# A change to a kernel

A Trainium2 kernel in Tile for eight cores. Each change is traced through the code before it is run; then its result is given, and at the end why.

## The inputs

From the reference program:

~~~python
D_MODEL = 1024
BATCH = 1
SEQ = 512
DEPTH = 1
GRID_W = 64
CTX_LEN = 256
EPS = 1e-6
N_MOD = 6
SGU_WIDTH = 1024
SGU_CHUNK = 128
SGU_GROUPS = 8
SGU_GROUP_DIM = SGU_WIDTH // SGU_GROUPS
GLA_HEADS = 4
GLA_KEY_DIM = D_MODEL // 2
GLA_VAL_DIM = D_MODEL
GLA_HEAD_K = GLA_KEY_DIM // GLA_HEADS
GLA_HEAD_V = GLA_VAL_DIM // GLA_HEADS
GLA_RANK = 16
GLA_GATE_NORMALIZER = 16.0
GLA_CHUNK = 64
D_FF = 2816
CONV_K = 3
IN_SPLITS = (SGU_WIDTH, SGU_WIDTH, GLA_KEY_DIM, GLA_VAL_DIM, D_MODEL, D_MODEL, GLA_KEY_DIM, GLA_VAL_DIM, 2 * GLA_RANK)
D_IN = sum(IN_SPLITS)
OFF_KVG = sum(IN_SPLITS[:6])
kernel_name = "hybrid_sgu_gla_convglu_prefix_dit"
_drawn_inputs = setup_float32
def setup_float32(seed: int = 0) -> dict:
    key = jax.random.key(0)
    ks = jax.random.split(key, 32)
    def nrm(k, shape, scale):
        return jax.random.normal(k, shape, jnp.float32) * scale
    def gain(k, shape):
        return 1.0 + nrm(k, shape, 0.1)
    D = D_MODEL
    return {
        "x": nrm(ks[0], (BATCH, SEQ, D), 1.0),
        "c": nrm(ks[1], (BATCH, D), 1.0),
        "ctx": nrm(ks[2], (BATCH, CTX_LEN, D), 1.0),
        "c_ctx": nrm(ks[3], (D,), 1.0),
        "w_ada": nrm(ks[4], (DEPTH, D, N_MOD * D), 0.5 * D ** -0.5),
        "b_ada": nrm(ks[5], (DEPTH, N_MOD * D), 0.01),
        "norm1_g": gain(ks[6], (DEPTH, D)),
        "norm2_g": gain(ks[7], (DEPTH, D)),
        "w_in": nrm(ks[8], (DEPTH, D, D_IN), D ** -0.5),
        "sgu_ln_g": gain(ks[9], (DEPTH, SGU_WIDTH)),
        "sgu_ln_b": nrm(ks[10], (DEPTH, SGU_WIDTH), 0.01),
        "sgu_w": nrm(ks[11], (DEPTH, SGU_GROUPS, SGU_CHUNK, SGU_CHUNK), 0.5 * SGU_CHUNK ** -0.5),
        "sgu_b": gain(ks[12], (DEPTH, SGU_GROUPS, SGU_CHUNK)),
        "gla_w2": nrm(ks[13], (DEPTH, 2, GLA_RANK, GLA_KEY_DIM), GLA_RANK ** -0.5),
        "gla_b2": nrm(ks[14], (DEPTH, 2, GLA_KEY_DIM), 0.1),
        "gla_norm_g": gain(ks[15], (DEPTH, GLA_VAL_DIM)),
        "w_br_a": nrm(ks[16], (DEPTH, SGU_WIDTH, D), SGU_WIDTH ** -0.5),
        "w_br_b": nrm(ks[17], (DEPTH, GLA_VAL_DIM, D), GLA_VAL_DIM ** -0.5),
        "w_o": nrm(ks[18], (DEPTH, D, D), D ** -0.5),
        "ffn_w_up": nrm(ks[19], (DEPTH, D, 2 * D_FF), D ** -0.5),
        "ffn_conv_w": nrm(ks[20], (DEPTH, CONV_K, CONV_K, D_FF), 1.0 / CONV_K),
        "ffn_conv_b": nrm(ks[21], (DEPTH, D_FF), 0.01),
        "ffn_w_down": nrm(ks[22], (DEPTH, D_FF, D), D_FF ** -0.5),
        "final_norm_g": gain(ks[23], (D,)),
    }
def setup_float32(seed=0):
    import zlib
    import numpy as np
    out = dict(_drawn_inputs(seed))
    spreads = {}
    factors = {'ctx': 4.032,
     'c_ctx': 6.136,
     'b_ada': 5.034,
     'sgu_ln_g': 8.0,
     'sgu_ln_b': 64.0,
     'sgu_b': 4.652,
     'gla_w2': 2.708,
     'gla_b2': 8.0,
     'gla_norm_g': 5.028,
     'ffn_conv_b': 31.983}
    for name, (base, spread) in spreads.items():
        noise = np.random.default_rng([zlib.crc32(name.encode()), seed]).standard_normal(out[name].shape)
        drawn = base * np.exp(spread * noise) if base else spread * noise
        out[name] = __import__('jax').numpy.asarray(drawn.astype(out[name].dtype))
    for name, factor in factors.items():
        out[name] = (out[name] * factor).astype(out[name].dtype)
    return out
def setup_inputs():
    return {k: jnp.asarray(v).astype(jnp.bfloat16) for k, v in setup_float32(0).items()}
~~~

## The kernel

This version passes the check below.

~~~python
from contextlib import ExitStack
from concourse import mybir
import concourse.bass as bass
BF = mybir.dt.bfloat16
F32 = mybir.dt.float32
I32 = mybir.dt.int32
AF = mybir.ActivationFunctionType
OP = mybir.AluOpType
AX = mybir.AxisListType
ET = mybir.EngineType
RG = [list(range(8))]
C8 = ("core_a", "core_b", "hbm")
EPS = 1e-6
PE0 = (7, 6, 0)
ALIAS = dict(th="hr0", gw="hr1", ca1="xs", ca2="xr", x1="junk", oall0="wba", oall1="wbb", h2r3="hc", h2r2="w_vs", h2r1="w_k", ca0="w_q", h2r0="hT", ysd0="hr0", ysd1="St", yrv0="wv", yrv1="hr1",
             x2="w_q", ge0="w_u", ge1="uT", x2q="kT", x2w="kd", ysd2="wg", yrv2="Eb", yrv3="Ei", ysd3="Ec")
def input_shard_spec():
    return {
        "x": (None, C8, None),
        "c": (None, C8),
        "ctx": (None, C8, None),
        "c_ctx": (C8,),
        "w_ada": (None, C8, None),
        "sgu_ln_g": (None, C8),
        "sgu_ln_b": (None, C8),
        "sgu_w": (None, C8, None, None),
        "sgu_b": (None, C8, None),
        "gla_w2": (None, "hbm", None, ("core_a", "core_b")),
        "gla_b2": (None, "hbm", ("core_a", "core_b")),
        "ffn_conv_w": (None, None, None, C8),
        "ffn_conv_b": (None, C8),
        "ffn_w_down": (None, C8, None),
    }
def kernel(tc, ins, outs):
    nc = tc.nc
    V, S, G, T = nc.vector, nc.scalar, nc.gpsimd, nc.tensor
    pid = nc.partition_id(engines=[ET.SP, ET.DVE])
    x, ctx = ins["x"], ins["ctx"]
    SYNC = mybir.DependencyInfo(mybir.DependencyClass.Sync, mybir.DependencyReason.DATA)
    with tc.sbuf_pool(name="sb", bufs=1) as sb, ExitStack() as es:
        es.enter_context(tc.manual_schedule(engines={ET.PE, ET.DVE, ET.Activation, ET.Pool}))
        pst = es.enter_context(ExitStack())
        pp = [pst.enter_context(tc.psum_pool(name="psA", bufs=4))]
        psv = pst.enter_context(ExitStack())
        pV = psv.enter_context(tc.psum_pool(name="psV", bufs=4))
        def psum(name, shape=(128, 512), dt=F32):
            return pp[0].tile(list(shape), dt, name=name, tag="ps")
        def t_(name, shape, dt=BF):
            return sb.tile(list(shape), dt, name=name, tag=ALIAS.get(name, name))
        class Exchange:
            def __init__(self, items):
                self.items = items
                self.cm = tc.collective(replica_groups=RG, shared_outs=[r for r, _, _ in items], sems=len(items))
                self.cc = self.cm.__enter__()
                self.sems, self.incs = list(self.cc.sems), []
            def send(self):
                r, s, k = self.items[len(self.incs)]
                pat = dict(rearrange="R P S F -> S P R F") if k == "a2a" else dict(repeat="R p f -> S p R f")
                self.incs.append(self.cc.remote_dma_broadcast_einops(r, s, remote_sem=self.sems[len(self.incs)], **pat))
            def close(self):
                while len(self.incs) < len(self.items):
                    self.send()
                for (r, _, _), m, i in zip(self.items, self.sems, self.incs):
                    self.cc.wait_inc(m, i, acquire=[r])
                self.cm.__exit__(None, None, None)
        def xch(items):
            Exchange(items).close()
        def newton(name, src, scale, shape, fill=lambda i: None):
            xx, y, t, w = [t_(f"{name}_{q}", shape, F32) for q in "xytw"]
            V.tensor_scalar(out=xx[:], in0=src, scalar1=scale, scalar2=EPS, op0=OP.mult, op1=OP.add)
            V.tensor_scalar(out=y[:].bitcast(I32), in0=xx[:].bitcast(I32), scalar1=-0.5, scalar2=1597463007.0, op0=OP.mult, op1=OP.add)
            fill(1)
            V.tensor_tensor(out=t[:], in0=y[:], in1=y[:], op=OP.mult)
            fill(2)
            V.tensor_tensor(out=w[:], in0=t[:], in1=xx[:], op=OP.mult)
            V.tensor_scalar(out=t[:], in0=w[:], scalar1=0.375, scalar2=-1.25, op0=OP.mult, op1=OP.add)
            V.tensor_tensor(out=w[:], in0=t[:], in1=w[:], op=OP.mult)
            V.scalar_tensor_tensor(out=y[:], in0=w[:], scalar=1.875, in1=y[:], op0=OP.add, op1=OP.mult)
            return y
        def rsqrt(name, src, n, shape):
            xx, y = t_(f"{name}_x", shape, F32), t_(f"{name}_y", shape, F32)
            V.tensor_scalar(out=xx[:], in0=src, scalar1=n * EPS, scalar2=None, op0=OP.add)
            G.tensor_tensor(out=y[:], in0=xx[:], in1=mhalf[0:shape[0], 0:shape[1]], op=OP.pow)
            return y
        lds = []
        def ld(out, in_, w=4, after=None):
            i = nc.sync.dma_start(out=out, in_=in_)
            if after is not None:
                tc.add_manual_dep(i.ins, after.ins.name, SYNC, reason="behind the row exchange")
            if w and len(lds) >= w:
                tc.add_manual_dep(i.ins, lds[-w].ins.name, SYNC, reason="load window")
            lds.append(i)
        xr = t_("xr", [96, 1024])
        cc2 = t_("cc2", [128, 2])
        vr = t_("vr", [56, 128])
        dum = t_("dum", [128, 1], F32)
        V.memset(dum[:], 0.0)
        mhalf = t_("mhalf", [128, 64], F32)
        V.memset(mhalf[:], -0.5)
        ld(xr[0:64, :], x[0])
        nc.scalar.dma_start(out=xr[64:96, :], in_=ctx[0])
        S.activation(dum[:], dum[:], AF.Tanh)
        nc.sync.dma_start(out=cc2[:, 0:1], in_=ins["c"].rearrange("o p -> p o"))
        nc.gpsimd.dma_start(out=cc2[:, 1:2], in_=ins["c_ctx"].rearrange("(p o) -> p o", o=1))
        wada = t_("wada", [128, 6144])
        ld(wada[:, 0:2048], ins["w_ada"][0][:, 0:2048], 0)
        win = ins["w_in"][0].rearrange("(k p) n -> p k n", p=128)
        wv = t_("wv", [128, 8, 272])
        ld(wv[:, :, 256:272], win[:, :, bass.ds((pid % 2) * 16 + 7168, 16)], 0)
        for h in range(2):
            ld(wv[:, 4 * h:4 * h + 4, 0:256], win[:, 4 * h:4 * h + 4, bass.ds((pid // 2) * 256 + 6144, 256)], 0)
        wk, wq, wu, wvs = [t_("w_" + n, [128, 8, 128]) for n in ("k", "q", "u", "vs")]
        h128 = (pid // 2) * 128
        w2 = t_("w2", [17, 128])
        nc.gpsimd.dma_start(out=vr[0:48, :], in_=ins["b_ada"].rearrange("o (r p) -> (o r) p", p=128))
        nc.gpsimd.dma_start(out=vr[48:56, :], in_=ins["norm1_g"].rearrange("o (r p) -> (o r) p", p=128))
        wg = t_("wg", [128, 8, 384])
        ident, ones, BD = [t_(n, [128, 128]) for n in ("ident", "ones", "BD")]
        mU, mL, mSU, mSL = [t_(n, [128, 128]) for n in ("mU", "mL", "mSU", "mSL")]
        V.memset(ones[:], 1.0)
        for m, op, c in ((ident, OP.is_equal, -1), (mU, OP.is_ge, 1), (mL, OP.is_ge, -1), (mSU, OP.is_gt, 1), (mSL, OP.is_gt, -1)):
            G.affine_select(out=m[:], in_=ones[:], pattern=[[c, 128]], compare_op=op, fill=0.0, base=0, channel_multiplier=-c)
        wu_zero = t_("wu_zero", [128, 512])
        V.memset(wu_zero[:], 0.0)
        fl8 = t_("fl8", [128, 8], F32)
        fl = t_("fl", [128, 2], F32)
        V.memset(fl8[:, 0::2], 0.0)
        V.memset(fl8[:, 1::2], 1.0)
        V.memset(BD[:], 0.0)
        V.memset(BD[0:64, 0:64], 1.0)
        V.memset(BD[64:128, 64:128], 1.0)
        gcol = t_("gcol", [128, 48], F32)
        V.memset(gcol[:, 8:32], 0.0)
        V.memset(gcol[:, 32:48], 0.5)
        V.tensor_copy(out=fl[:, 0:1], in_=fl8[:, bass.ds(pid, 1)])
        V.tensor_scalar(out=fl[:, 1:2], in0=fl[:, 0:1], scalar1=-1.0, scalar2=1.0, op0=OP.mult, op1=OP.add)
        vz = [t_(f"vz{i}", [128, 4, 256]) for i in range(2)]
        V.memset(vz[0][64:128], 0.0)
        V.memset(vz[1][0:64], 0.0)
        lrT = t_("lrT", [17, 6, 128])
        apad = [t_(f"apad{j}", [128, 10, 66]) for j in range(3)]
        TC = t_("TC", [128, 2, 128])
        tmp = t_("tmp", [128, 128])
        mc = t_("mc", [128, 2, 256])
        def blend(out, a, b):
            V.tensor_tensor(out=tmp[:], in0=b[:], in1=a[:], op=OP.subtract)
            V.scalar_tensor_tensor(out=out, in0=tmp[:], scalar=fl[:, 0:1], in1=a[:], op0=OP.mult, op1=OP.add)
        mS = t_("mS", [128, 1, 64])
        def masks():
            blend(TC[:, 0, :], mU, mL)
            V.tensor_tensor(out=TC[:, 0, :], in0=TC[:, 0, :], in1=BD[:], op=OP.mult)
            V.tensor_tensor(out=TC[:, 1, :], in0=BD[:], in1=TC[:, 0, :], op=OP.subtract)
        def masks_c():
            blend(mc[:, 0, 0:128], mSL, mSU)
            V.tensor_copy(out=mc[:, 1, 128:256], in_=mc[:, 0, 0:128])
            V.tensor_scalar(out=mc[:, 0, 128:256], in0=ones[:], scalar1=fl[:, 0:1], scalar2=None, op0=OP.mult)
            V.tensor_scalar(out=mc[:, 1, 0:128], in0=ones[:], scalar1=fl[:, 1:2], scalar2=None, op0=OP.mult)
            for h in (0, 64):
                V.tensor_copy(out=mS[h:h + 64, 0, :], in_=TC[h:h + 64, 0, h:h + 64])
        junk = t_("junk", [128, 1024])
        ss1 = t_("ss1", [96, 1], F32)
        S.activation(junk[0:96, :], xr[:], AF.Square, accum_out=ss1[:])
        sc_e = t_("sc_e", [128, 2], F32)
        S.activation(sc_e[:], cc2[:], AF.Tanh, scale=0.5)
        ad1 = t_("ad1", [128, 32], F32)
        ad1r = t_("ad1r", [128, 8, 32], F32)
        hs = t_("hs", [128, 2, 384])
        hr = [t_(f"hr{h}", [128, 8, 384]) for h in range(2)]
        X1 = Exchange([(ad1r[:], ad1[:], "ag"), (hr[0][:], hs[:, 0, :], "ag"), (hr[1][:], hs[:, 1, :], "ag")])
        rv = rsqrt("rv", ss1[:], 1024, [96, 1])
        V.tensor_scalar(out=sc_e[:], in0=sc_e[:], scalar1=0.5, scalar2=0.5, op0=OP.mult, op1=OP.add)
        scb = t_("scb", [128, 2])
        V.tensor_tensor(out=scb[:], in0=sc_e[:], in1=cc2[:], op=OP.mult)
        ad_p = psum("ad_p", [128, 16, 2])
        for j in range(16):
            T.matmul(ad_p[:, j, :], lhsT=wada[:, j * 128:(j + 1) * 128], rhs=scb[:], start=True, stop=True)
        xs = t_("xs", [96, 1024])
        xs_p = [psum(f"xs_p{h}", [128, 4, 64], BF) for h in range(2)]
        xc_p = [pV.tile([128, 4, 32], BF, name=f"xc_p{h}", tag="pv") for h in range(2)]
        for h in range(2):
            V.tensor_scalar(out=xs[:, h * 512:h * 512 + 512], in0=xr[:, h * 512:h * 512 + 512], scalar1=rv[:], scalar2=32.0, op0=OP.mult, op1=OP.mult)
            if h == 1:
                V.tensor_copy(out=ad1[:], in_=ad_p[:].rearrange("p a b -> p (a b)"))
            for k in range(4):
                T.transpose(xs_p[h][:, k, :], xs[0:64, (4 * h + k) * 128:(4 * h + k + 1) * 128], ident[0:64, 0:64])
            for k in range(4):
                T.transpose(xc_p[h][:, k, :], xs[64:96, (4 * h + k) * 128:(4 * h + k + 1) * 128], ident[64:96, 64:96])
        for h in range(2):
            V.tensor_copy(out=hs[:, h, 0:256].rearrange("p (k c) -> p k c", k=4), in_=xs_p[h][:])
            hcopy = S.copy(out=hs[:, h, 256:384].rearrange("p (k c) -> p k c", k=4), in_=xc_p[h][:])
        X1.close()
        nc.gpsimd.dma_start(out=w2[0:16, :], in_=ins["gla_w2"][0, 0])
        nc.gpsimd.dma_start(out=w2[16:17, :], in_=ins["gla_b2"][0])
        vr2 = t_("vr2", [26, 128])
        nc.gpsimd.dma_start(out=vr2[0:8, :], in_=ins["norm2_g"].rearrange("o (r p) -> (o r) p", p=128))
        nc.gpsimd.dma_start(out=vr2[8:16, :], in_=ins["final_norm_g"].rearrange("(r p) -> r p", p=128))
        nc.gpsimd.dma_start(out=vr2[16:24, :], in_=ins["gla_norm_g"].rearrange("o (r p) -> (o r) p", p=128))
        nc.gpsimd.dma_start(out=vr2[24:25, :], in_=ins["sgu_ln_g"][:, :])
        nc.gpsimd.dma_start(out=vr2[25:26, :], in_=ins["sgu_ln_b"][:, :])
        sw = t_("sw", [128, 128])
        nc.gpsimd.dma_start(out=sw[:], in_=ins["sgu_w"][0, 0])
        bB = t_("bB", [128, 128])
        nc.gpsimd.dma_start(out=bB[:], in_=ins["sgu_ln_b"][0].partition_broadcast(128))
        bsB = t_("bsB", [128, 128])
        nc.gpsimd.dma_start(out=bsB[:], in_=ins["sgu_b"][0, 0].partition_broadcast(128))
        cwr = t_("cwr", [10, 352])
        nc.gpsimd.dma_start(out=cwr[0:9, :], in_=ins["ffn_conv_w"][0].rearrange("a b c -> (a b) c"))
        nc.gpsimd.dma_start(out=cwr[9:10, :], in_=ins["ffn_conv_b"][:, :])
        for wt, base in ((wk, 5632), (wq, 2048), (wvs, 1024), (wu, 0)):
            off = (h128 if base in (2048, 5632) else pid * 128) + base
            for h in range(2):
                ld(wt[:, 4 * h:4 * h + 4], win[:, 4 * h:4 * h + 4, bass.ds(off, 128)], 3, hcopy)
        for k in range(0, 8, 2):
            ld(wg[:, k:k + 2], win[:, k:k + 2, bass.ds(pid * 384 + 2560, 384)])
        for h in range(4):
            ld(wada[:, 2048 + 1024 * h:3072 + 1024 * h], ins["w_ada"][0][:, 2048 + 1024 * h:3072 + 1024 * h])
        wba, wbb, wo = [t_(n, [128, 8, 1024]) for n in ("wba", "wbb", "wo")]
        wos = ins["w_o"][0].rearrange("(k p) n -> p k n", p=128)
        for wt, nm in ((wba, "w_br_a"), (wbb, "w_br_b")):
            src = ins[nm][0].rearrange("(k p) n -> p k n", p=128)
            for k in range(8):
                ld(wt[:, k], src[:, k])
        for k in range(4):
            ld(wo[:, k], wos[:, k])
        wup = t_("wup", [128, 8, 704])
        wdn = t_("wdn", [128, 3, 1024])
        def late_loads(after):
            for k in range(4, 8):
                ld(wo[:, k], wos[:, k], 3, after)
            wus = ins["ffn_w_up"][0].rearrange("(k p) n -> p k n", p=128)
            p352 = pid * 352
            for k in range(0, 8, 2):
                for a in range(2):
                    ld(wup[:, k:k + 2, 352 * a:352 * a + 352], wus[:, k:k + 2, bass.ds(p352 + 2816 * a, 352)])
            for j in range(3):
                n = 128 if j < 2 else 96
                ld(wdn[0:n, j], ins["ffn_w_down"][0][128 * j:128 * j + n])
        v1_p = psum("v1_p", [128, 56], BF)
        T.transpose(v1_p[:], vr[0:56, :], ident[0:56, 0:56])
        vT = t_("vT", [128, 82], F32)
        V.tensor_copy(out=vT[:, 0:56], in_=v1_p[:])
        bada, n1g, n2g, fng = vT[:, 0:48], vT[:, 48:56], vT[:, 56:64], vT[:, 64:72]
        glg, sgg = vT[:, 72:80], vT[:, 80:81]
        def warm(name, lhsT, n):
            p = psum(name)
            for _ in range(n):
                T.matmul(p[:], lhsT=lhsT, rhs=wu_zero[:], start=True, stop=True)
        warm("warm1", hs[:, 1, 0:128], 7)
        m1 = t_("m1", [128, 16, 2], F32)
        V.tensor_reduce(out=m1[:].rearrange("p a b -> p (a b)"), in_=ad1r[:].rearrange("p r f -> p f r"), axis=AX.X, op=OP.add)
        V.tensor_tensor(out=m1[:], in0=m1[:], in1=bada[:, 0:16].unsqueeze(2).to_broadcast([128, 16, 2]), op=OP.add)
        gs = t_("gs", [128, 8, 2], F32)
        V.scalar_tensor_tensor(out=gs[:], in0=m1[:, 8:16, :], scalar=1.0, in1=n1g.unsqueeze(2).to_broadcast([128, 8, 2]), op0=OP.add, op1=OP.mult)
        hT = t_("hT", [128, 8, 8, 64])
        hc = t_("hc", [128, 8, 8, 32])
        for k in range(8):
            src = hr[k // 4]
            j = k % 4
            V.tensor_scalar(out=hT[:, k], in0=src[:, :, j * 64:j * 64 + 64], scalar1=gs[:, k, 0:1], scalar2=m1[:, k, 0:1], op0=OP.mult, op1=OP.add)
            S.activation(hc[:, k], src[:, :, 256 + j * 32:288 + j * 32], AF.Identity, scale=gs[:, k, 1:2], bias=m1[:, k, 1:2])
        V.memset(lrT[:], 1.0)
        for j in range(3):
            V.memset(apad[j][:], 0.0)
        hTf = hT[:].rearrange("p k r c -> p k (r c)")
        hcf = hc[:].rearrange("p k r c -> p k (r c)")
        def rows(t, k):
            return hTf[:, k, t * 128:(t + 1) * 128] if t < 4 else hcf[:, k, (t - 4) * 128:(t - 3) * 128]
        def projT(name, w, rhs, n):
            p = psum(name)
            for k in range(8):
                T.matmul(p[:, 0:n], lhsT=w[:, k, :], rhs=rhs[:, k, :], start=(k == 0), stop=(k == 7))
            return p
        vcx = t_("vcx", [128, 2, 256])
        lr = t_("lr", [128, 6, 16])
        bigp = lambda name, shape: pV.tile(shape, F32, name=name, tag="pv")
        v_p = [bigp(f"v_p{t}", [128, 272])[:] for t in range(4)] + [psum(f"v_p{t}", [128, 272])[:] for t in (4, 5)]
        def val(t, ks):
            for k in ks:
                T.matmul(v_p[t], lhsT=rows(t, k), rhs=wv[:, k, :], start=(k == 0), stop=(k == 7))
        for k in range(7):
            for t in range(4):
                val(t, (k,))
        for t in range(4):
            val(t, (7,))
            V.tensor_copy(out=lr[:, t, :], in_=v_p[t][:, 256:272])
        for t in range(4):
            for i in range(2):
                V.tensor_copy(out=vz[i][64 * i:64 * i + 64, t, :], in_=v_p[t][64 * i:64 * i + 64, 0:256])
        for t in range(4, 6):
            val(t, range(8))
            S.copy(out=lr[:, t, :], in_=v_p[t][:, 256:272])
            S.copy(out=vcx[:, t - 4, :], in_=v_p[t][:, 0:256])
        masks()
        kT = t_("kT", [128, 8, 64])
        kTf = kT[:].rearrange("p n c -> p (n c)")
        kc = t_("kc", [128, 256])
        sp = t_("sp", [128, 6, 128])
        def lr_t(ts):
            p = psum(f"lr_p{ts[0]}", [16, len(ts), 128], BF)
            for i, t in enumerate(ts):
                T.transpose(p[:, i, :], lr[:, t, :], ident[:])
            S.copy(out=lrT[0:16, ts[0]:ts[-1] + 1, :], in_=p[:])
        def decay(ts):
            p = psum(f"z_p{ts[0]}", [128, len(ts), 128])
            for i, t in enumerate(ts):
                T.matmul(p[:, i, :], lhsT=lrT[:, t, :], rhs=w2[:], start=True, stop=True)
            S.activation(sp[:, ts[0]:ts[-1] + 1, :], p[:], AF.Softplus, scale=-1.0)
        lr_t(range(4))
        p = projT("k_p", wk, hTf, 512)
        V.tensor_copy(out=kTf, in_=p[:])
        lr_t(range(4, 6))
        decay(range(4))
        masks_c()
        p = projT("kc_p", wk, hcf, 256)
        V.tensor_copy(out=kc[:], in_=p[:, 0:256])
        decay(range(4, 6))
        mi_p = psum("mi_p", [128, 184], BF)
        v2_p, cw_p, swT_p = mi_p[:, 0:26], mi_p[:, 26:56].rearrange("p (j q) -> p j q", j=3), mi_p[:, 56:184]
        T.transpose(v2_p, vr2[:], ident[0:26, 0:26])
        cw = t_("cw", [128, 3, 10], F32)
        for j in range(3):
            n = 128 if j < 2 else 96
            T.transpose(cw_p[0:n, j, :], cwr[:, j * 128:j * 128 + n], ident[0:10, 0:10])
        T.transpose(swT_p, sw[:], ident[:])
        q_p, d_p = bigp("q_p", [128, 512])[:], bigp("d_p", [128, 264])
        b_p, c_p = bigp("b_p", [128, 4, 128]), bigp("c_p", [128, 4, 128])
        for t in range(4):
            T.matmul(c_p[:, t, :], lhsT=sp[:, t, :], rhs=TC[:, 1, :], start=True, stop=True)
        for t in range(4):
            T.matmul(b_p[:, t, :], lhsT=sp[:, t, :], rhs=TC[:, 0, :], start=True, stop=True)
        for t in range(2):
            T.matmul(d_p[:, 8:264], lhsT=sp[:, 4 + t, :], rhs=mc[:, t, :], start=(t == 0), stop=(t == 1))
        for t in range(4):
            T.matmul(d_p[:, 2 * t:2 * t + 2], lhsT=sp[:, t, :], rhs=BD[:, 0:128:64], start=True, stop=True)
        for k in range(8):
            T.matmul(q_p, lhsT=wq[:, k, :], rhs=hTf[:, k, :], start=(k == 0), stop=(k == 7))
        V.tensor_copy(out=vT[:, 56:82], in_=v2_p)
        V.tensor_copy(out=cw[:, 0:2, :], in_=cw_p[:, 0:2, :])
        V.tensor_copy(out=cw[0:96, 2, :], in_=cw_p[0:96, 2, :])
        swT = t_("swT", [128, 128])
        V.tensor_copy(out=swT[:], in_=swT_p)
        V.tensor_scalar(out=gcol[:, 0:8], in0=glg, scalar1=8.0, scalar2=None, op0=OP.mult)
        V.tensor_scalar(out=fng, in0=fng, scalar1=32.0, scalar2=None, op0=OP.mult)
        gsel = t_("gsel", [128, 6], F32)
        V.tensor_copy(out=gsel[:, 0:3], in_=gcol[:, bass.ds(pid * 3, 3)])
        V.tensor_copy(out=gsel[:, 3:6], in_=gcol[:, bass.ds(pid * 3 + 24, 3)])
        dg = [t_(f"dg{j}", [128, max(9 - PE0[j], 1), 128]) for j in range(3)]
        def diag(j):
            n = 128 if j < 2 else 96
            for q in range(PE0[j], 9):
                V.tensor_scalar(out=dg[j][0:n, q - PE0[j], 0:n], in0=ident[0:n, 0:n], scalar1=cw[0:n, j, q:q + 1], scalar2=None, op0=OP.mult)
        diag(0)
        diag(1)
        i16 = 1.0 / 16
        Eb, Ei, Ec = [t_(n, [128, 512]) for n in ("Eb", "Ei", "Ec")]
        dec = t_("dec", [128, 8], F32)
        Ex = t_("Ex", [128, 256])
        bf = b_p[:].rearrange("p t c -> p (t c)")
        S.activation(Ec[:], c_p[:].rearrange("p t c -> p (t c)"), AF.Exp, scale=-i16)
        S.activation(Ex[:], d_p[:, 8:264], AF.Exp, scale=-i16)
        S.activation(dec[:], d_p[:, 0:8], AF.Exp, scale=-i16)
        S.activation(Eb[:], bf, AF.Exp, scale=-i16)
        S.activation(Ei[:], bf, AF.Exp, scale=i16)
        qd, ki, kd = [t_(n, [128, 8, 64]) for n in ("qd", "ki", "kd")]
        kcd = t_("kcd", [128, 256])
        V.tensor_tensor(out=kd[:].rearrange("p n c -> p (n c)"), in0=kTf, in1=Ec[:], op=OP.mult)
        V.tensor_tensor(out=kcd[:], in0=kc[:], in1=Ex[:], op=OP.mult)
        ex_p = psum("ex_p", [128, 128])
        T.matmul(ex_p[:], lhsT=bB[:], rhs=swT[:], start=True, stop=True)
        extra = t_("extra", [128, 1, 128], F32)
        V.tensor_tensor(out=extra[:, 0, :], in0=ex_p[:], in1=bsB[:], op=OP.add)
        kp, kp2 = psum("kdr_p", [128, 4, 128], BF), psum("kcr_p", [128, 2, 128], BF)
        vs_p = []
        kdf = kd[:].rearrange("p n c -> p (n c)")
        for t in range(4):
            T.transpose(kp[:, t, :], kdf[:, t * 128:(t + 1) * 128], ident[:])
        for t in range(2):
            T.transpose(kp2[:, t, :], kcd[:, t * 128:(t + 1) * 128], ident[:])
        def vs_mm(ts):
            vs_p.append(psum(f"vs_p{ts[0]}", [128, 2, 128]))
            for t in ts:
                for k in range(8):
                    T.matmul(vs_p[-1][:, t % 2, :], lhsT=rows(t, k), rhs=wvs[:, k, :], start=(k == 0), stop=(k == 7))
        vs_mm(range(2))
        V.scalar_tensor_tensor(out=qd[:].rearrange("p n c -> p (n c)"), in0=q_p, scalar=128.0 ** -0.5, in1=Eb[:], op0=OP.mult, op1=OP.mult)
        kr = t_("kr", [128, 6, 128])
        V.tensor_copy(out=kr[:, 4:6], in_=kp2[:])
        V.tensor_copy(out=kr[:, 0:4], in_=kp[:])
        St = t_("St", [128, 8, 256])
        uc_p = psum("uc_p", [128, 256])
        for t in range(2):
            T.matmul(uc_p[:], lhsT=kr[:, 4 + t, :], rhs=vcx[:, t, :], start=(t == 0), stop=(t == 1))
        psv.close()
        pU = pst.enter_context(tc.psum_pool(name="psU", bufs=1, reuse_waits="tile"))
        U = pU.tile([128, 8, 256], F32, name="U", tag="U")
        for n in range(8):
            T.matmul(U[:, n, :], lhsT=kr[:, n // 2, :], rhs=vz[n % 2][:, n // 2, :], start=True, stop=True)
        vs_mm(range(2, 4))
        V.tensor_tensor(out=ki[:].rearrange("p n c -> p (n c)"), in0=kTf, in1=Ei[:], op=OP.mult)
        vsg = t_("vsg", [128, 4, 128])
        st = t_("st", [128, 8], F32)
        for i in range(4):
            S.activation(vsg[:, i, :], vs_p[i // 2][:, i % 2, :], AF.Gelu, accum_out=st[:, i:i + 1])
            S.activation(junk[:, 0:128], vsg[:, i, :], AF.Square, accum_out=st[:, 4 + i:5 + i])
        str_ = t_("str", [128, 8, 8], F32)
        xch([(str_[:], st[:], "ag")])
        u_p = projT("u_p", wu, hTf, 512)
        uT = t_("uT", [128, 512])
        S.activation(uT[:], u_p[:], AF.Gelu)
        sc_p = psum("sc_p", [128, 4, 64])
        for n in range(8):
            h = (n % 2) * 64
            T.matmul(sc_p[h:h + 64, n // 2, :], lhsT=ki[:, n, :], rhs=qd[:, n, :], start=True, stop=True)
        par = pid % 2
        slot = [par * (7 - t) + (1 - par) * t for t in range(8)]
        V.tensor_copy(out=St[:, bass.ds(slot[0], 1), :], in_=uc_p[:].unsqueeze(1))
        for t in range(7):
            s0, s1 = slot[t], slot[t + 1]
            V.scalar_tensor_tensor(out=St[:, bass.ds(s1, 1), :], in0=St[:, bass.ds(s0, 1), :], scalar=dec[:, bass.ds(s0, 1)],
                                   in1=U[:, bass.ds(s0, 1), :], op0=OP.mult, op1=OP.add)
        sm = t_("sm", [128, 4, 64])
        V.tensor_tensor(out=sm[:], in0=sc_p[:], in1=mS[:].to_broadcast([128, 4, 64]), op=OP.mult)
        gsd = t_("gsd", [128, 8, 3, 64])
        th, gw = t_("th", [128, 3, 512]), t_("gw", [128, 3, 512])
        def gate_mm(j, p, ks):
            for k in ks:
                T.matmul(p[:], lhsT=wg[:, k, j * 128:(j + 1) * 128], rhs=hTf[:, k, :], start=(k == 0), stop=(k == 7))
        def gate_act(j, p):
            S.activation(th[:, j, :], p[:], AF.Tanh, scale=0.5)
            S.activation(gw[:, j, :], p[:], AF.Identity, scale=gsel[:, j:j + 1], bias=gsel[:, 3 + j:4 + j])
        def gate_out(j):
            return V.scalar_tensor_tensor(out=gsd[:, :, j, :], in0=th[:, j, :].rearrange("p (r c) -> p r c", r=8), scalar=1.0,
                                   in1=gw[:, j, :].rearrange("p (r c) -> p r c", r=8), op0=OP.add, op1=OP.mult)
        f3 = lambda t: t[:].rearrange("p s a b -> p s (a b)")
        osd = t_("osd", [128, 8, 2, 64])
        orv = t_("orv", [128, 8, 2, 64])
        aT = t_("aT", [128, 8, 64])
        arv = t_("arv", [128, 8, 64])
        XA = Exchange([(f3(orv), f3(osd), "a2a"), (arv[:], aT[:], "a2a")])
        g_p0 = psum("g_p0")
        gate_mm(0, g_p0, range(4))
        for vt in range(2):
            op_ = psum(f"o_p{vt}", [128, 8, 64])
            vs_ = slice(vt * 128, vt * 128 + 128)
            for n in range(8):
                T.matmul(op_[:, n, :], lhsT=vz[n % 2][:, n // 2, vs_], rhs=sm[:, n // 2, :], start=True, stop=False)
                T.matmul(op_[:, n, :], lhsT=St[:, n, vs_], rhs=qd[:, n, :], start=False, stop=True)
            S.copy(out=osd[:, :, vt, :], in_=op_[:])
        XA.send()
        gate_mm(0, g_p0, range(4, 8))
        gate_act(0, g_p0)
        stt = t_("stt", [128, 8], F32)
        V.tensor_reduce(out=stt[:], in_=str_[:].rearrange("p r f -> p f r"), axis=AX.X, op=OP.add)
        V.tensor_scalar(out=stt[:], in0=stt[:], scalar1=1.0 / 1024, scalar2=None, op0=OP.mult)
        var = t_("var", [128, 4], F32)
        V.tensor_tensor(out=var[:], in0=stt[:, 0:4], in1=stt[:, 0:4], op=OP.mult)
        V.tensor_tensor(out=var[:], in0=stt[:, 4:8], in1=var[:], op=OP.subtract)
        rl = rsqrt("rl", var[:], 1, [128, 4])
        vh = t_("vh", [128, 4, 128])
        for t in range(4):
            V.tensor_scalar(out=vh[:, t, :], in0=vsg[:, t, :], scalar1=stt[:, t:t + 1], scalar2=rl[:, t:t + 1], op0=OP.subtract, op1=OP.mult)
        g_p1 = psum("g_p1")
        gate_mm(1, g_p1, range(4))
        s_p = psum("s_p", [128, 4, 128])
        for t in range(4):
            T.matmul(s_p[:, t, :], lhsT=vh[:, t, :], rhs=swT[:], start=True, stop=True)
        gate_mm(1, g_p1, range(4, 8))
        gate_act(1, g_p1)
        o8 = t_("o8", [128, 4, 2, 64])
        ov = orv[:].rearrange("p (h d) t c -> p h d t c", d=2)
        osq = t_("osq", [128, 4, 2, 64])
        sf = t_("sf", [128, 4, 128])
        V.scalar_tensor_tensor(out=sf[:], in0=s_p[:], scalar=sgg, in1=extra[:].to_broadcast([128, 4, 128]), op0=OP.mult, op1=OP.add)
        V.tensor_tensor(out=aT[:].rearrange("p r c -> p (r c)"), in0=sf[:].rearrange("p t c -> p (t c)"), in1=uT[:], op=OP.mult)
        XA.close()
        V.tensor_tensor(out=o8[:], in0=ov[:, :, 0], in1=ov[:, :, 1], op=OP.add)
        V.tensor_tensor(out=osq[:], in0=o8[:], in1=o8[:], op=OP.mult)
        gate_out(0)
        gate_out(1)
        pst.close()
        pp[0] = es.enter_context(tc.psum_pool(name="psC", bufs=8, reuse_waits="tile"))
        for i in range(4):
            psum(f"skip{i}")
        def gate_half(h):
            r4, sl = slice(4 * h, 4 * h + 4), slice(256 * h, 256 * h + 256)
            return V.scalar_tensor_tensor(out=gsd[:, r4, 2, :], in0=th[:, 2, sl].rearrange("p (r c) -> p r c", r=4), scalar=1.0,
                                          in1=gw[:, 2, sl].rearrange("p (r c) -> p r c", r=4), op0=OP.add, op1=OP.mult)
        g_p2 = [psum(f"g_p2{i}", [128, 256]) for i in range(2)]
        def g2_half(i):
            sl = slice(256 * i, 256 * i + 256)
            for k in range(8):
                T.matmul(g_p2[i][:], lhsT=wg[:, k, 256:384], rhs=hTf[:, k, sl], start=(k == 0), stop=(k == 7))
            S.activation(th[:, 2, sl], g_p2[i][:], AF.Tanh, scale=0.5)
            S.activation(gw[:, 2, sl], g_p2[i][:], AF.Identity, scale=gsel[:, 2:3], bias=gsel[:, 5:6])
        g2_half(0)
        g2_half(1)
        ssr_p = psum("ssr_p", [64, 4])
        for h in range(4):
            for t in range(2):
                T.matmul(ssr_p[:, h:h + 1], lhsT=osq[:, h, t, :], rhs=ones[:, 0:1], start=(t == 0), stop=(t == 1))
        xr_p = psum("xr_p", [128, 8, 64], BF)
        for k in range(8):
            T.transpose(xr_p[:, k, :], xr[0:64, k * 128:(k + 1) * 128], ident[0:64, 0:64])
        pA = psum("pA", [128, 8, 64])
        def own(p, w, r, ms=range(8), m0=0):
            for m in ms:
                for k in range(8):
                    T.matmul(p[:, m - m0, :], lhsT=w[:, k, m * 128:(m + 1) * 128], rhs=r[:, k, :], start=(k == 0), stop=(k == 7))
        ro = rsqrt("ro", ssr_p[:], 256, [64, 4])
        gate_half(0)
        late_loads(gate_half(1))
        grv = t_("grv", [128, 8, 3, 64])
        gates = grv[:].rearrange("p r t c -> p (r t) c")
        ad2 = t_("ad2", [128, 32], F32)
        ad2r = t_("ad2r", [128, 8, 32], F32)
        XG = Exchange([(f3(grv), f3(gsd), "a2a"), (ad2r[:], ad2[:], "ag")])
        XG.send()
        dro = t_("dro", [64, 4, 64])
        V.tensor_tensor(out=dro[:], in0=ident[0:64, 0:64].unsqueeze(1).to_broadcast([64, 4, 64]), in1=ro[:].unsqueeze(2).to_broadcast([64, 4, 64]), op=OP.mult)
        own(pA, wba, arv, range(2))
        ad2_p = psum("ad2_p", [128, 32])
        for j in range(32):
            T.matmul(ad2_p[:, j:j + 1], lhsT=wada[:, 2048 + j * 128:2048 + (j + 1) * 128], rhs=scb[:, 0:1], start=True, stop=True)
        S.copy(out=ad2[:], in_=ad2_p[:])
        own(pA, wba, arv, range(2, 3))
        rb_p = psum("rb_p", [128, 4, 1, 64])
        T.matmul(rb_p[:].rearrange("p h o c -> p (h o c)"), lhsT=ones[0:64, :], rhs=dro[:].rearrange("p h c -> p (h c)"), start=True, stop=True)
        own(pA, wba, arv, range(3, 8))
        XG.close()
        og = t_("og", [128, 4, 2, 64])
        V.tensor_tensor(out=og[:], in0=o8[:], in1=rb_p[:].to_broadcast([128, 4, 2, 64]), op=OP.mult)
        xT = t_("xT", [128, 8, 64])
        S.copy(out=xT[:], in_=xr_p[:])
        on = t_("on", [128, 8, 64])
        V.tensor_tensor(out=on[:], in0=og[:].rearrange("p h t c -> p (h t) c"), in1=gates[:, 0:8], op=OP.mult)
        tA, mg = t_("tA", [128, 8, 64]), t_("mg", [128, 8, 64])
        V.tensor_tensor(out=tA[:], in0=pA[:], in1=gates[:, 8:16], op=OP.mult)
        M3 = ((0, 3), (3, 6), (6, 8))
        for i, (a, b) in enumerate(M3):
            sl = slice(a, b)
            pB = psum(f"pB{i}", [128, b - a, 64])
            own(pB, wbb, on, range(a, b), a)
            V.tensor_tensor(out=mg[:, sl], in0=pB[:], in1=gates[:, 16 + a:16 + b], op=OP.mult)
            V.tensor_tensor(out=mg[:, sl], in0=mg[:, sl], in1=tA[:, sl], op=OP.add)
        m2 = t_("m2", [128, 32], F32)
        V.tensor_reduce(out=m2[:], in_=ad2r[:].rearrange("p r f -> p f r"), axis=AX.X, op=OP.add)
        V.tensor_tensor(out=m2[:], in0=m2[:], in1=bada[:, 16:48], op=OP.add)
        g1, sh2, sc2, g2 = [m2[:, 8 * i:8 * i + 8] for i in range(4)]
        gs2 = t_("gs2", [128, 8], F32)
        ones32 = t_("ones32", [64, 128], F32)
        V.memset(ones32[:], 32.0)
        V.scalar_tensor_tensor(out=gs2[:], in0=sc2, scalar=1.0, in1=n2g, op0=OP.add, op1=OP.mult)
        x1 = t_("x1", [128, 8, 64], F32)
        x1g = t_("x1g", [128, 8, 64])
        n2q = t_("n2q", [128, 8, 64])
        n2p = psum("n2p", [64, 1])
        HP = ((0, 1), (1, 3), (3, 5), (5, 8))
        h2 = [t_(f"h2{i}", [128, b - a, 64]) for i, (a, b) in enumerate(HP)]
        h2r = [t_(f"h2r{i}", [128, 8, (b - a) * 64]) for i, (a, b) in enumerate(HP)]
        for a, b in M3:
            sl, w = slice(a, b), b - a
            pY = psum(f"pY{a}", [128, w, 64])
            own(pY, wo, mg, range(a, b), a)
            for m in range(a, b):
                V.scalar_tensor_tensor(out=x1[:, m], in0=pY[:, m - a], scalar=g1[:, m:m + 1], in1=xT[:, m], op0=OP.mult, op1=OP.add)
            S.activation(n2q[:, sl], x1[:, sl], AF.Square)
            for m in range(a, b):
                S.activation(x1g[:, m], x1[:, m], AF.Copy, scale=gs2[:, m:m + 1])
        for k in range(8):
            T.matmul(n2p[:], lhsT=n2q[:, k, :], rhs=ones[:, 0:1], start=(k == 0), stop=(k == 7))
        warm("warm2", ident[:], 5)
        rn = rsqrt("rn", n2p[:], 1024, [64, 1])
        drn = t_("drn", [64, 64], F32)
        V.tensor_scalar(out=drn[:], in0=ident[0:64, 0:64], scalar1=rn[:], scalar2=None, op0=OP.mult)
        rn2 = psum("rn2", [128, 64])
        T.matmul(rn2[:], lhsT=ones32[:], rhs=drn[:], start=True, stop=True)
        warm("warm4", ident[:], 4)
        for i, (a, b) in enumerate(HP):
            V.tensor_tensor(out=h2[i][:], in0=x1g[:, a:b], in1=rn2[:].unsqueeze(1).to_broadcast([128, b - a, 64]), op=OP.mult)
            V.tensor_tensor(out=h2[i][:], in0=h2[i][:], in1=sh2[:, a:b].unsqueeze(2).to_broadcast([128, b - a, 64]), op=OP.add)
        f2 = lambda t: t[:].rearrange("p k c -> p (k c)")
        xch([(h2r[i][:], f2(h2[i]), "ag") for i in range(4)])
        diag(2)
        h2v = [h2r[i][:].rearrange("p r (k c) -> p k r c", c=64) for i in range(4)]
        gsn = t_("gsn", [128, 3, 512])
        late, up = [], {}
        def up_mm(j, i):
            n = 128 if j < 2 else 96
            k0, k1 = HP[i]
            for a, p in enumerate(up[j]):
                for k in range(k0, k1):
                    T.matmul(p[0:n, :], lhsT=wup[:, k, 352 * a + j * 128:352 * a + j * 128 + n], rhs=h2v[i][:, k - k0], start=(k == 0), stop=(k == 7))
        def flush():
            while late:
                late.pop(0)()
        for j in range(3):
            n = 128 if j < 2 else 96
            if j == 0:
                up[0] = psum("up_a0"), psum("up_v0")
                up_mm(0, 0)
                up[1] = psum("up_a1"), psum("up_v1")
                up_mm(1, 0)
            elif j == 2:
                up[2] = psum("up_a2"), psum("up_v2")
                up_mm(2, 0)
            for i in range(1, 4):
                up_mm(j, i)
            pa, pv = up[j]
            S.copy(out=apad[j][0:n, 1:9, 1:65], in_=pa[0:n, :].rearrange("p (r c) -> p r c", r=8))
            tap = lambda q: apad[j][0:n, q // 3:q // 3 + 8, q % 3:q % 3 + 64]
            if PE0[j] < 9:
                pc = psum(f"cv{j}")
                for q in range(PE0[j], 9):
                    T.matmul(pc[0:n, :], lhsT=dg[j][0:n, q - PE0[j], 0:n], rhs=tap(q), start=(q == PE0[j]), stop=(q == 8))
            if PE0[j]:
                ca = t_(f"ca{j}", [128, 8, 64], F32)
                V.tensor_scalar(out=ca[0:n], in0=tap(0), scalar1=cw[0:n, j, 0:1], scalar2=None, op0=OP.mult)
                for q in range(1, PE0[j]):
                    V.scalar_tensor_tensor(out=ca[0:n], in0=tap(q), scalar=cw[0:n, j, q:q + 1], in1=ca[0:n], op0=OP.mult, op1=OP.add)
                    if q == 2:
                        flush()
                if PE0[j] < 9:
                    V.tensor_tensor(out=ca[0:n], in0=ca[0:n], in1=pc[0:n, :].rearrange("p (r c) -> p r c", r=8), op=OP.add)
                conv = ca[0:n].rearrange("p r c -> p (r c)")
            else:
                conv = pc[0:n, :]
            if not PE0[j]:
                flush()
            def mulv(j=j, n=n, pv=pv, conv=conv):
                ge = t_(f"ge{j}", [128, 512])
                S.activation(ge[0:n, :], conv, AF.Gelu, bias=cw[0:n, j, 9:10])
                V.tensor_tensor(out=gsn[0:n, j, :], in0=pv[0:n, :], in1=ge[0:n, :], op=OP.mult)
            late.append(mulv)
        flush()
        PC = ((0, 4), (4, 6), (6, 7), (7, 8))
        ysd = [t_(f"ysd{i}", [128, 8, b - a, 64]) for i, (a, b) in enumerate(PC)]
        yrv = [t_(f"yrv{i}", [128, 8, (b - a) * 64]) for i, (a, b) in enumerate(PC)]
        XY = Exchange([(yrv[i][:], f3(ysd[i]), "a2a") for i in range(len(PC))])
        for i, (a, b) in enumerate(PC):
            hv = 2 if i == 3 else 1
            r = 8 // hv
            dn = {(m, h): psum(f"dn{m}{h}", [128, r, 64]) for m in range(a, b) for h in range(hv)}
            for j, (m, h) in [(j, d) for j in range(2) for d in dn] + [(2, d) for d in dn]:
                n = 128 if j < 2 else 96
                T.matmul(dn[m, h][:].rearrange("p r c -> p (r c)"), lhsT=wdn[0:n, j, m * 128:(m + 1) * 128],
                         rhs=gsn[0:n, j, h * 256:h * 256 + r * 64], start=(j == 0), stop=(j == 2))
            for (m, h), p in dn.items():
                o = ysd[i][:, h * 4:h * 4 + r, m - a, :]
                if (m + h) % 2 == (i == 3):
                    S.activation(o, p[:], AF.Copy, scale=g2[:, m:m + 1])
                else:
                    V.tensor_scalar(out=o, in0=p[:], scalar1=g2[:, m:m + 1], scalar2=None, op0=OP.mult)
            XY.send()
        XY.close()
        x2 = t_("x2", [128, 8, 64], F32)
        x2q, x2w = t_("x2q", [128, 8, 64]), t_("x2w", [128, 8, 64])
        of_p = [psum(f"of_p{h}", [64, 4, 128], BF) for h in range(2)]
        fs_p = psum("fs_p", [64, 1])
        def fin(a, b):
            for k in range(a, b):
                if k == 7:
                    T.matmul(fs_p[:], lhsT=x2q[:, k, :], rhs=ones[:, 0:1], start=False, stop=True)
                T.transpose(of_p[k // 4][:, k % 4, :], x2w[:, k, :], ident[:])
                if k < 7:
                    T.matmul(fs_p[:], lhsT=x2q[:, k, :], rhs=ones[:, 0:1], start=(k == 0), stop=False)
        for i, (a, b) in enumerate(PC):
            sl, w = slice(a, b), b - a
            p2 = psum(f"p2{i}", [128, w, 64])
            for r in range(8):
                T.matmul(p2[:].rearrange("p m c -> p (m c)"), lhsT=ident[:], rhs=yrv[i][:, r, :], start=(r == 0), stop=(r == 7))
            V.tensor_tensor(out=x2[:, sl], in0=p2[:], in1=x1[:, sl], op=OP.add)
            S.activation(x2q[:, sl], x2[:, sl], AF.Square)
            V.tensor_tensor(out=x2w[:, sl], in0=x2[:, sl], in1=fng[:, sl].unsqueeze(2).to_broadcast([128, w, 64]), op=OP.mult)
        fin(0, 8)
        rf = rsqrt("rf", fs_p[:], 1024, [64, 1])
        ofr = [t_(f"ofr{h}", [64, 512]) for h in range(2)]
        oall = [t_(f"oall{h}", [64, 8, 512]) for h in range(2)]
        ofv = [of_p[h][:].rearrange("p k c -> p (k c)") for h in range(2)]
        V.tensor_scalar(out=ofr[0][:], in0=ofv[0], scalar1=rf[:], scalar2=None, op0=OP.mult)
        S.activation(ofr[1][:], ofv[1], AF.Copy, scale=rf[:])
        xch([(oall[h][:], ofr[h][:], "ag") for h in range(2)])
        ov_ = outs[0][0].rearrange("(r p) f -> p r f", p=64)
        for h in range(2):
            nc.sync.dma_start(out=ov_[:, :, h * 512:h * 512 + 512], in_=oall[h][:])
~~~

## The check

Each version is built for the chip and then run in the instruction-level simulator with its race detector on. The run must end, and the outputs must be finite and agree with the reference within bounds. A version can fail by a data race, a semaphore race, a deadlock, NaN or inf, wrong values, a read of memory that it has not written, or a refusal by the build. The simulator fills memory that was never written with NaN and refuses most reads of bytes that still belong to an earlier tile. Tile gives a tile its slot at its first write; tiles of one tag take their slots in the order in which the code first writes them, while other ready work may be reordered; a deadlock over slots is found when the kernel is built.

## Change 1, to the kernel above

~~~diff
--- before.py
+++ after.py
@@ -1,6 +1,8 @@
 from contextlib import ExitStack
 from concourse import mybir
 import concourse.bass as bass
+from concourse.libnrt import PhysicalAddress, physical_to_logical_core_id
+from concourse.replica_groups import get_dma_mask_from_physical
 BF = mybir.dt.bfloat16
 F32 = mybir.dt.float32
 I32 = mybir.dt.int32
@@ -12,7 +14,7 @@
 C8 = ("core_a", "core_b", "hbm")
 EPS = 1e-6
 PE0 = (7, 6, 0)
-ALIAS = dict(th="hr0", gw="hr1", ca1="xs", ca2="xr", x1="junk", oall0="wba", oall1="wbb", h2r3="hc", h2r2="w_vs", h2r1="w_k", ca0="w_q", h2r0="hT", ysd0="hr0", ysd1="St", yrv0="wv", yrv1="hr1",
+ALIAS = dict(th="hr0", gw="hr1", ca1="xs", ca2="xr", x1="junk", oall="wba", ofr="wbb", h2r3="hc", h2r2="w_vs", h2r1="w_k", ca0="w_q", h2r0="hT", ysd0="hr0", ysd1="St", yrv0="wv", yrv1="hr1",
              x2="w_q", ge0="w_u", ge1="uT", x2q="kT", x2w="kd", ysd2="wg", yrv2="Eb", yrv3="Ei", ysd3="Ec")
 def input_shard_spec():
     return {
@@ -564,17 +566,16 @@
             for m in range(a, b):
                 V.scalar_tensor_tensor(out=x1[:, m], in0=pY[:, m - a], scalar=g1[:, m:m + 1], in1=xT[:, m], op0=OP.mult, op1=OP.add)
             S.activation(n2q[:, sl], x1[:, sl], AF.Square)
-            for m in range(a, b):
-                S.activation(x1g[:, m], x1[:, m], AF.Copy, scale=gs2[:, m:m + 1])
         for k in range(8):
             T.matmul(n2p[:], lhsT=n2q[:, k, :], rhs=ones[:, 0:1], start=(k == 0), stop=(k == 7))
-        warm("warm2", ident[:], 5)
+        warm("warm2", ident[:], 4)
         rn = rsqrt("rn", n2p[:], 1024, [64, 1])
+        V.tensor_tensor(out=x1g[:], in0=x1[:], in1=gs2[:].unsqueeze(2).to_broadcast([128, 8, 64]), op=OP.mult)
         drn = t_("drn", [64, 64], F32)
         V.tensor_scalar(out=drn[:], in0=ident[0:64, 0:64], scalar1=rn[:], scalar2=None, op0=OP.mult)
         rn2 = psum("rn2", [128, 64])
         T.matmul(rn2[:], lhsT=ones32[:], rhs=drn[:], start=True, stop=True)
-        warm("warm4", ident[:], 4)
+        warm("warm4", ident[:], 6)
         for i, (a, b) in enumerate(HP):
             V.tensor_tensor(out=h2[i][:], in0=x1g[:, a:b], in1=rn2[:].unsqueeze(1).to_broadcast([128, b - a, 64]), op=OP.mult)
             V.tensor_tensor(out=h2[i][:], in0=h2[i][:], in1=sh2[:, a:b].unsqueeze(2).to_broadcast([128, b - a, 64]), op=OP.add)
@@ -663,6 +664,8 @@
                 T.transpose(of_p[k // 4][:, k % 4, :], x2w[:, k, :], ident[:])
                 if k < 7:
                     T.matmul(fs_p[:], lhsT=x2q[:, k, :], rhs=ones[:, 0:1], start=(k == 0), stop=False)
+        def weigh(a, b):
+            V.tensor_tensor(out=x2w[:, a:b], in0=x2[:, a:b], in1=fng[:, a:b].unsqueeze(2).to_broadcast([128, b - a, 64]), op=OP.mult)
         for i, (a, b) in enumerate(PC):
             sl, w = slice(a, b), b - a
             p2 = psum(f"p2{i}", [128, w, 64])
@@ -670,15 +673,29 @@
                 T.matmul(p2[:].rearrange("p m c -> p (m c)"), lhsT=ident[:], rhs=yrv[i][:, r, :], start=(r == 0), stop=(r == 7))
             V.tensor_tensor(out=x2[:, sl], in0=p2[:], in1=x1[:, sl], op=OP.add)
             S.activation(x2q[:, sl], x2[:, sl], AF.Square)
-            V.tensor_tensor(out=x2w[:, sl], in0=x2[:, sl], in1=fng[:, sl].unsqueeze(2).to_broadcast([128, w, 64]), op=OP.mult)
+            if i:
+                weigh(*PC[i - 1])
+        weigh(*PC[-1])
         fin(0, 8)
         rf = rsqrt("rf", fs_p[:], 1024, [64, 1])
-        ofr = [t_(f"ofr{h}", [64, 512]) for h in range(2)]
-        oall = [t_(f"oall{h}", [64, 8, 512]) for h in range(2)]
-        ofv = [of_p[h][:].rearrange("p k c -> p (k c)") for h in range(2)]
-        V.tensor_scalar(out=ofr[0][:], in0=ofv[0], scalar1=rf[:], scalar2=None, op0=OP.mult)
-        S.activation(ofr[1][:], ofv[1], AF.Copy, scale=rf[:])
-        xch([(oall[h][:], ofr[h][:], "ag") for h in range(2)])
+        ofr = t_("ofr", [64, 1024])
+        oall = t_("oall", [64, 8, 1024])
+        for h, e in enumerate((V, S)):
+            hs_ = slice(512 * h, 512 * h + 512)
+            if e is V:
+                V.tensor_scalar(out=ofr[:, hs_], in0=of_p[h][:].rearrange("p k c -> p (k c)"), scalar1=rf[:], scalar2=None, op0=OP.mult)
+            else:
+                S.activation(ofr[:, hs_], of_p[h][:].rearrange("p k c -> p (k c)"), AF.Copy, scale=rf[:])
+        with tc.collective(replica_groups=RG, shared_outs=[oall[:]], sems=1) as cc:
+            for arm in tc.SwitchCoreId([ET.Pool]):
+                r = arm.logical % 8
+                phys = next(p for p in range(128) if physical_to_logical_core_id(p, arm.node_id_4) == arm.logical - r)
+                pa = PhysicalAddress.from_phys(phys, node_id=arm.node_id_4)
+                free = get_dma_mask_from_physical(int(arm) % 128, phys)
+                mask = sum(1 << e for e in [e for e in range(16) if free >> e & 1][:8])
+                cc.remote_dma(oall[:, r, :], ofr[:], remote_sem=cc.sems[0], pid=pa.pnc, routing_id=pa.rid, dma_engine_mask=mask)
+                if r == 0:
+                    cc.wait_inc(cc.sems[0], 64, acquire=[oall[:]])
         ov_ = outs[0][0].rearrange("(r p) f -> p r f", p=64)
-        for h in range(2):
-            nc.sync.dma_start(out=ov_[:, :, h * 512:h * 512 + 512], in_=oall[h][:])
+        nc.sync.dma_start(out=ov_[:, 0:4], in_=oall[:, 0:4])
+        nc.scalar.dma_start(out=ov_[:, 4:8], in_=oall[:, 4:8])
~~~

### Trace

1. Hunks in the diff's order.
 - Imports: `PhysicalAddress`, `physical_to_logical_core_id` and `get_dma_mask_from_physical`.
 - `ALIAS`: `oall0`/`oall1` on `wba`/`wbb` become `oall` on `wba` and `ofr` on `wbb`.
 - Norm 2: eight ScalarE `x1g` copies become one VectorE product after `rn`; `warm2` goes 5 to 4, `warm4` 4 to 6.
 - `weigh(a, b)`: the `x2w` product moves one piece later.
 - The ending: one `ofr` [64, 1024] and one `oall` [64, 8, 1024]. The two-item "ag" exchange becomes a `tc.collective` with one semaphore and one `remote_dma` per core; `wait_inc` stands only in the arm with `r == 0`.
 - Output: two DMAs, rows 0:4 on sync and 4:8 on scalar, on every core.

2. Does the new `x1g` write have its operands ready, and is it legal? `x1` is written for m = 0..7 in the three trips of `M3`, all earlier on VectorE. `gs2` is written by `V.scalar_tensor_tensor(out=gs2[:], ...)` before that loop. Shapes are [128, 8, 64] against [128, 8, 1] broadcast to 64; both inputs start at partition 0 in SBUF, so the Trainium skill's warning about a VectorE operation whose inputs start in different quadrants does not apply. The first reader is `V.tensor_tensor(out=h2[i][:], in0=x1g[:, a:b], ...)`, later on the same engine, and Tile generates that semaphore. The arithmetic is the same: x1 times gs2, rounded to bf16.

3. Do the changed warm counts disturb PSUM slots? `warm` calls `psum(name)` once and then runs n matmuls with `start=True, stop=True`. The number of `ps` tiles in psC is unchanged, and so is the order in which the code first writes them. The outputs are never read. Closed.

4. Is every column of `x2w` written before `fin(0, 8)`? PC = ((0,4),(4,6),(6,7),(7,8)). Trip i = 0 calls no `weigh`. Trip 1 calls `weigh(0,4)`, trip 2 `weigh(4,6)`, trip 3 `weigh(6,7)`, and `weigh(*PC[-1])` does (7,8). All eight columns are covered, and each reads `x2` columns written by an earlier VectorE add. The `kd` slot behind `x2w` is [128, 8, 64] bf16, the same size; its last reads are the transposes into `kp`, long before. `fin` follows all four calls, so the transposes read written data.

5. Do the new tiles fit their tags? `oall` takes 8 * 1024 * 2 = 16384 bytes per partition, exactly `wba`'s 8 * 1024 * 2. `ofr` takes 2048 bytes in `wbb`'s 16384. Separate `ofr0` and `ofr1` tags of 1024 bytes each vanish, so space shrinks. `wba` was last read by `own(pA, wba, arv, range(3, 8))`, and `wbb` by `own(pB, wbb, on, ...)`. The tags can be handed over before the end.

6. Do the two engines collide filling `ofr`? VectorE reads `of_p[0]` and writes columns 0:512; ScalarE reads `of_p[1]` and writes 512:1024. `of_p[0]` and `of_p[1]` are separate PSUM tiles, hence separate banks under Tile. Both read `rf`, in SBUF. The source is whole before the send, provided Tile tracks `ofr[:]` as a read of `remote_dma`, as it tracks other operands.

7. Where does each send go? For logical core L, `r = arm.logical % 8`, and `phys` is the physical core whose logical id is `arm.logical - r`.
 - L = 0: r = 0, target logical 0, written slice `oall[:, 0, :]`.
 - L = 3: r = 3, target logical 0, slice `oall[:, 3, :]`.
 - L = 7: r = 7, target logical 0, slice `oall[:, 7, :]`.
 All eight senders aim at the base core of the group. The slices are disjoint and together cover r = 0..7, so that core's `oall` becomes whole: 8 pieces of [64, 1024].

8. Does the count 64 mean all data? The mask keeps the first eight free engines, `[...][:8]`. The Trainium skill's DMA page says each participating engine's last descriptor posts +1 to the semaphore after its data. If a remote write with eight engines in its mask posts eight, then 8 senders * 8 = 64, and 64 is reached only when all have landed. 64 partitions divide evenly by eight. The body of `remote_dma` and the number of free engines per pair are not printed, so this rests on the mask holding eight bits. A short mask would leave core 0 waiting.

9. Can a remote write strike core 0 while `wba` is still being read there? The old `xch` entered the same `tc.collective(replica_groups=RG, shared_outs=...)`, and the new block enters it with `shared_outs=[oall[:]]`, which declares the region to the group. The handshake body is not printed. As data flow, every sender has already consumed core 0's down-projection piece through `XY`, which core 0 sent after its `wba` matmuls. Nothing printed points to a conflict.

10. Are the output reads ordered behind the wait on core 0? `cc.wait_inc(cc.sems[0], 64, acquire=[oall[:]])` sits on Pool inside the arm; the sync and scalar DMAs come after the block and read `oall`. Tile makes the cross-engine wait from the acquire. The two DMAs read different row blocks and write different rows of the output, so their order does not matter.

11. What do cores 1 to 7 read? For L = 3, `pa` names logical core 0, so the slice of `oall` written is core 0's. No core sends to core 3: the only target expression is `arm.logical - r`, which is 0 for the whole group. The arm with r = 3 has no `wait_inc`. Core 3 then still runs
 `nc.sync.dma_start(out=ov_[:, 0:4], in_=oall[:, 0:4])`
 and the matching scalar DMA. These are outside the arms and carry no core test.
 Before them, what filled those bytes on core 3? `oall` is on tag `wba`, filled by `ld(wt[:, k], src[:, k])` with `w_br_a`. Partitions 0..63 of the slot hold 16384 bytes of that weight each. No instruction on core 3 and no remote send writes `oall` there.
 In the old ending "ag" repeated every core's piece to all eight receivers, so each core's `oall` was whole. That property is gone.

12. What does the check make of this? The bytes read on cores 1 to 7 still belong to the earlier tile `wba`, and the simulator refuses such a read. Could declaring `shared_outs=[oall[:]]` on every core, or the traced `remote_dma` destination, count as a local write and hide it? The bookkeeping is not printed. If hidden, those cores put finite bf16 weights into their outputs; that would be wrong values if those outputs are compared, and would go unnoticed if only core 0's output is taken. Which outputs are compared is not printed either. The shape of the change, a gather to core 0 with unconditional stores left on, suggests an intent that only core 0's output counts.

13. Weighing. Steps 2 to 6 close. Step 8 leaves a small doubt over the engine mask, which would give a hang. Step 11 is the main fault and is met on every schedule: seven cores store an `oall` that nothing has written there. By the stated rule on earlier tiles' bytes, the forecast is a refused read; second comes a pass, should only core 0 be compared and the stale read be hidden by the collective's declaration; third, wrong values.

Verdict before the run: it reads memory that it has not written, or goes out of bounds (chance of passing: 42 in 100).

### Result

The version read memory that it had not written, or went out of bounds.

~~~text
concourse.bass_interp.WorkerFailure: Worker process crashed during simulation: 2 (exit code 1), 4 (exit code 1), 5 (exit code 1), 6 (exit code 1), 7 (exit code 1), 8 (exit code 1)
Worker 2 raised RuntimeError: Attempt to read data for sbuf tensor oall_1404 (id: 158) accessed memory that's potentially conflicting with
- wba_278 (line 51, id: 57)
(The other workers' errors are in this exception's `raised`, and on stderr.)
~~~

## Why change 1 failed

Another version passed the same check. Against the failing version:

~~~diff
--- before.py
+++ after.py
@@ -697,5 +697,7 @@
                 if r == 0:
                     cc.wait_inc(cc.sems[0], 64, acquire=[oall[:]])
         ov_ = outs[0][0].rearrange("(r p) f -> p r f", p=64)
-        nc.sync.dma_start(out=ov_[:, 0:4], in_=oall[:, 0:4])
-        nc.scalar.dma_start(out=ov_[:, 4:8], in_=oall[:, 4:8])
+        for arm in tc.SwitchCoreId([ET.SP, ET.Activation]):
+            if arm.logical % 8 == 0:
+                nc.sync.dma_start(out=ov_[:, 0:4], in_=oall[:, 0:4])
+                nc.scalar.dma_start(out=ov_[:, 4:8], in_=oall[:, 4:8])
~~~

Every core's send aims at one place: `phys` is the core whose logical id is `arm.logical - r`, the base core of the group, so `cc.remote_dma(oall[:, r, :], ofr[:], ...)` fills `oall` on that core alone. The old "ag" exchange had filled it on all eight.

The two stores `nc.sync.dma_start(out=ov_[:, 0:4], ...)` and `nc.scalar.dma_start(out=ov_[:, 4:8], ...)` still ran on every core. On the other seven, `oall` (tag `wba` through `ALIAS`) was never written, and its bytes still belonged to the `w_br_a` weights. The message names that pair for one worker: a read of `oall_1404` that conflicts with `wba_278`. Its first line lists six crashed workers; by the code all seven cores make the same read. A count declared by `wait_inc` makes this core's later accesses of the acquired buffer wait for the increments; it cannot bring data to a core that nobody sends to. Where arms declare different counts, the join pads the smaller ones up to the largest, so the stores on the seven cores were not left waiting for 64 increments: they ran and read the stale bytes.

The rule, that most reads of bytes that still belong to an earlier tile are refused, is stated with the check and shown by the message.

The repair puts both stores under `if arm.logical % 8 == 0:`, so only the core that receives the pieces reads `oall`. That removes the bad reads.

On a chip (not run) the seven cores would store whatever their SBUF held, likely weights, into their own `outs`. Whether that harms the result depends on which cores' outputs are used, which is not printed.

The trace in hindsight. The forecast was right. Steps 7 and 11 decided it: the target is the base core for every sender, while the stores carry no core test. Step 12's open doubt, whether `shared_outs` or the traced destination could hide the stale bytes, is settled by the message: neither did. Step 12's guess that only core 0's output counts fits the passing version, which stores there alone.

Step 8's doubt about a short mask is settled by the pass of the other version, which keeps the same mask and the count 64; its reckoning of eight increments per sender rested on the unprinted body of `remote_dma`. Step 9's handshake rested on left-out lines, and the same block passed there.

Step 10 puts `wait_inc` on Pool as if it were an instruction there; by default it executes nothing, and the later accesses of `oall` wait, so the step's conclusion about core 0 stands.

To carry over. When an all-gather becomes a gather to one core, check on each other core who writes the receive buffer, and whether every later reader of it is limited to the core that receives.
